# A change to a kernel

A Trainium2 kernel in raw Bass. Each change is traced through the code before it is run; then its result is given, and at the end why.

## The inputs

From the reference program:

~~~python
D_MODEL = 1024
BATCH = 1
SEQ = 512
DEPTH = 1
CHUNK = 64
HEAD_DIM = 64
SB_HEADS = 8
FOX_HEADS = 8
SB_WIDTH = SB_HEADS * HEAD_DIM
FOX_WIDTH = FOX_HEADS * HEAD_DIM
MIX_WIDTH = SB_WIDTH + FOX_WIDTH
FFN_HIDDEN = 2816
Q_BLOCK = 128
N_SUBLAYERS = 3
EPS = 1e-6
IN_COLS = 3 * SB_WIDTH + 4 * FOX_WIDTH + FOX_HEADS
kernel_name = 'hybrid_stickbreak_forgetting_macaron_block'
_drawn_inputs = setup_inputs
def setup_inputs(seed: int = 0) -> dict:
    key = jax.random.key(seed)
    ks = jax.random.split(key, 24)
    f32 = jnp.float32
    def nrm(k, shape, s):
        return jax.random.normal(k, shape, f32) * s
    def gain(k, shape):
        return 1.0 + 0.05 * jax.random.normal(k, shape, f32)
    d = D_MODEL
    return {
        'x': jax.random.normal(ks[0], (BATCH, SEQ, d), f32),
        'c': jax.random.normal(ks[1], (BATCH, d), f32),
        'w_ada': nrm(ks[2], (DEPTH, d, 3 * N_SUBLAYERS * d), 0.5 * d ** -0.5),
        'b_ada': nrm(ks[3], (DEPTH, 3 * N_SUBLAYERS * d), 0.02),
        'g_ffn1': gain(ks[4], (DEPTH, d)),
        'w_ffn1_up': nrm(ks[5], (DEPTH, d, 2 * FFN_HIDDEN), d ** -0.5),
        'w_ffn1_down': nrm(ks[6], (DEPTH, FFN_HIDDEN, d), FFN_HIDDEN ** -0.5),
        'g_mix': gain(ks[7], (DEPTH, d)),
        'w_in': nrm(ks[8], (DEPTH, d, IN_COLS), d ** -0.5),
        'b_forget': 2.0 + 0.5 * jax.random.normal(ks[9], (DEPTH, FOX_HEADS), f32),
        'g_fox_q': gain(ks[10], (DEPTH, HEAD_DIM)),
        'g_fox_k': gain(ks[11], (DEPTH, HEAD_DIM)),
        'g_sb_out': gain(ks[12], (DEPTH, SB_WIDTH)),
        'g_fox_out': gain(ks[13], (DEPTH, FOX_WIDTH)),
        'w_out': nrm(ks[14], (DEPTH, MIX_WIDTH, d), MIX_WIDTH ** -0.5),
        'g_ffn2': gain(ks[15], (DEPTH, d)),
        'w_ffn2_up': nrm(ks[16], (DEPTH, d, 2 * FFN_HIDDEN), d ** -0.5),
        'w_ffn2_down': nrm(ks[17], (DEPTH, FFN_HIDDEN, d), FFN_HIDDEN ** -0.5),
        'g_final': gain(ks[18], (d,)),
    }
def setup_inputs(seed=0):
    import zlib
    import numpy as np
    out = dict(_drawn_inputs(seed))
    spreads = {}
    factors = {'g_ffn1': 7.599,
     'g_mix': 3.992,
     'g_fox_q': 8.0,
     'g_fox_k': 8.0,
     'g_sb_out': 27.889,
     'g_fox_out': 42.478,
     'g_ffn2': 7.903}
    for name, (base, spread) in spreads.items():
        noise = np.random.default_rng([zlib.crc32(name.encode()), seed]).standard_normal(out[name].shape)
        drawn = base * np.exp(spread * noise) if base else spread * noise
        out[name] = __import__('jax').numpy.asarray(drawn.astype(out[name].dtype))
    for name, factor in factors.items():
        out[name] = (out[name] * factor).astype(out[name].dtype)
    return out
~~~

## The kernel

This version passes the check below. Parts that the changes do not touch are left out, as marked.

~~~python
from contextlib import ExitStack
import concourse.bass as bass
from concourse import mybir
ALU = mybir.AluOpType
ACT = mybir.ActivationFunctionType
F32 = mybir.dt.float32
F32R = mybir.dt.float32r
BF16 = mybir.dt.bfloat16
AX_X = mybir.AxisListType.X
EXP_LN_SET = "natural_log_exp_and_others"
P = 128
SEQ = 512
TB = SEQ // P
D = 1024
KC = D // P
FFN = 2816
FC = FFN // P
HD = 64
JOBS = 8
SBJ = 4
EPS = 1e-6
N_IDENT, N_CONSTS = 4, 15
NEG = -(2.0 ** 126)
WS = 1024
DOWN_PARTS = ((0, 8), (8, 8), (16, 6))
NAT_PARTS = ((0, 2), (2, 2), (4, 1), (5, 1)) + tuple((k, 2) for k in range(6, 22, 2))
NADA = 9 * KC
NBLOCK = 9
B_LOOP = 2
XR_BANK = (0, 1, 2, 3, 0, 1, 1, 3)
PIECES = ((1, 0), (1, 1), (0, 0), (0, 1))
SCALE_A, SCALE_B, SHIFT_A, SHIFT_B = range(4)
UP_BLOCKS = (FC - 2) // 4
DOWN_CHUNKS = (3, 3, 2, 0)
T_UP1 = 0
T_DOWN1 = T_UP1 + 2 * FC
T_MIX = T_DOWN1 + 3 * KC
N_MIX = 4 * 2 + 2 * JOBS + (JOBS - SBJ)
T_OUT = T_MIX + N_MIX
T_UP2 = T_OUT + KC
T_DOWN2 = T_UP2 + 2 * FC
N_TILES = T_DOWN2 + 2 * len(NAT_PARTS)
RAW = 4
SPLIT = 2
UNITS = (
# ... lines 46 to 51 left out
PT_BLOCKS = 13
ZERO_BLOCK = 11
def chunks():
    order = [(name[0], int(name[1])) for name in (
        "q0 k0 v0 q1 k1 q2 k2 v1 v2 q3 k3 q4 k4 q5 k5 g4 g5 v3 q6 k6 q7 k7 g6 g7").split()]
    out, tile = [], T_MIX
    for kind, n in order:
        out.append((kind, n, {"v": 0, "q": 0, "k": 1, "g": n % 2}[kind], tile))
        tile += 2 if kind == "v" else 1
    assert tile == T_MIX + N_MIX
    return out
CHUNKS = chunks()
PERIOD = ("StPaamUdamvbtDTxxLxE", "SmPdaabTvtUtEamxDL")
LAG_STAT, LAG_BANK, LAG_TILE = 4, 1, 5
BEHIND = 18
def halves_due(p):
    return int(4 + 2.05 * min(p + 1, 5) + 1.55 * min(max(p - 4, 0), 20) + 0.95 * max(p - 24, 0))
# ... lines 69 to 72 left out
    def emit(*step):
        steps.append(step)
        spent[0] += array.get(step[0], 0)
    def banks_of(c):
        return (0, 1) if CHUNKS[c][0] == "v" else (CHUNKS[c][2],)
    def move(force=False):
        if not chains or (chains[0][0][0] == "stat" and not force and spent[0] - since["chain"] < LAG_STAT):
            return
        stage = chains[0].pop(0)
        emit(*stage)
        since["chain"] = since[stage] = spent[0]
        if stage[0] == "scale" and norms[stage[1]][2] is not None:
            for b in banks_of(norms[stage[1]][2]):
                since[b] = spent[0]
        if not chains[0]:
            chains.pop(0)
    def tick(force=False):
        if evacs:
            for b in banks_of(evacs[0][1]):
                since[b] = spent[0]
            emit(*evacs.pop(0))
        move(force)
    def head_norm(kind, n, chunk=None):
        m = len(norms)
        norms.append((kind, n, chunk))
        chains.append([("square", m), ("stat", m), ("scale", m), ("part", m)])
# ... lines 99 to 103 left out
    def unread():
        return ([c for _, c in evacs]
                + [norms[chain[0][1]][2] for chain in chains
                   if chain[0][0] != "forget" and norms[chain[0][1]][2] is not None and chain[0][0] != "part"])
    def proj(force=True):
        c, part, half = queue[0]
# ... lines 110 to 140 left out
    def made_first(j):
        return ([("evac", c) for c, chunk in enumerate(CHUNKS) if chunk[0] in "qk" and chunk[1] == j < SBJ]
                + [("part", m) for m, norm in enumerate(norms) if norm[0] in "qk" and norm[1] == j])
    def split():
        for step in splits:
            emit(*step)
            since["tile", step[1]] = spent[0]
        splits.clear()
# ... lines 149 to 156 left out
        before = units[p - 1] if p else None
# ... lines 158 to 213 left out
STEPS, NORMS = mixer_steps()
# ... lines 215 to 217 left out
):
    ctx = ExitStack()
    with ctx:
        def sem(name):
            return ctx.enter_context(nc.semaphore(name))
        slab = ctx.enter_context(nc.sbuf_tensor("slab", [P, 207 * 256], F32))
        top = [0]
        def size(shape, dt):
            n = 2 if dt == BF16 else 4
            for s in shape[1:]:
                n *= s
            return -(-n // 32) * 32
        def at(name, shape, dt, offset):
            return nc.alloc_sbuf_tensor_at(name, shape, dt, offset=slab_base + offset)
        def keep(name, shape, dt=F32):
            t = at(name, shape, dt, top[0])
            top[0] += size(shape, dt)
            return t
# ... lines 236 to 240 left out
        ident = keep("ident", [P, P])
# ... lines 242 to 245 left out
        ones = keep("ones", [P, 1])
        rowsel_f = keep("rowsel_f", [HD, JOBS])
        rowsel = keep("rowsel", [HD, JOBS], F32R)
        vcol = keep("vcol", [P, P])
        ada = keep("ada", [P, NADA])
        amp = keep("amp", [P, KC])
        gate = keep("gate", [P, KC])
        cond = keep("cond", [P, KC])
        gq8 = keep("gq8", [P, 1])
        b_f = keep("b_f", [JOBS, 1])
        small = keep("small", [P, 32])
# ... lines 257 to 259 left out
        tmp = at("tmp", [P, 4, SEQ], F32, tmp_offset)
        ssum = keep("ssum", [P, SEQ])
# ... lines 262 to 265 left out
        region = top[0]
        hid_hi = at("hid_hi", [P, FC, SEQ], F32R, region)
        hid_lo = at("hid_lo", [P, FC, SEQ], F32R, region + FC * SEQ * 4)
        ada_w = at("ada_w", [P, 2, D], F32, region + 2 * FC * SEQ * 4)
        ada_acc = at("ada_acc", [P, D], F32, region + 2 * FC * SEQ * 4 + 2 * D * 4)
        xr_nat = at("xr_nat", [P, TB, D], F32, region)
        x_nat = at("x_nat", [P, TB, D], F32, region + TB * D * 4)
        xr = at("xr", [P, KC, SEQ], F32, region + TB * D * 4)
        vecs = at("vecs", [P, P], F32, region + 109056)
        ada_first = at("ada_first", [P, 4, KC, SEQ], F32, region + 2 * TB * D * 4)
        w2_hi = at("w2_hi", [P, SPLIT, WS], F32R, region)
        w2_lo = at("w2_lo", [P, SPLIT, WS], F32R, region + SPLIT * WS * 4)
# ... lines 278 to 303 left out
        bank = [ctx.enter_context(nc.psum_tensor(f"bank{i}", [P, SEQ], F32)) for i in range(8)]
        wf_zero = sem("wf_zero")
        piece_in = [[sem(f"piece{p}_in{n}") for n in range(KC // 2)] for p in range(4)]
        nat_sq, nat_ln, nat_rstd, xr_scaled = sem("nat_sq"), sem("nat_ln"), sem("nat_rstd"), sem("xr_scaled")
        xr_turned, xr_ready = sem("xr_turned"), sem("xr_ready")
        ada_red, amp_done = sem("ada_red"), sem("amp_done")
        rowsel_done, sq_zero = sem("rowsel_done"), sem("sq_zero")
        cond_e, cond_1, cond_r = sem("cond_e"), sem("cond_1"), sem("cond_r")
        vec_zero, vec_in, fbias_in, wf_in = sem("vec_zero"), sem("vec_in"), sem("fbias_in"), sem("wf_in")
# ... lines 313 to 323 left out
        xn_done, h_hi_done, h_done = sem("xn_done"), sem("h_hi_done"), sem("h_done")
        ada_mul, ada_col, ada_out, coef = sem("ada_mul"), sem("ada_col"), sem("ada_out"), sem("coef")
# ... lines 326 to 354 left out
        def col(row, n=1):
            return vcol[:, row:row + n]
        R_BADA, R_G = 0, (NADA, NADA + KC, NADA + 2 * KC)
        R_GO = NADA + 3 * KC
        R_C = R_GO + JOBS
        R_GQ, R_GK = R_C + KC, R_C + KC + 1
        def tile8(buf, slot, k=KC):
            return buf[:, slot, 0:WS].rearrange("p (k n) -> p k n", k=KC)[:, 0:k, :]
        def tile4(buf, slot):
            return buf[:, slot, :].rearrange("p (k n) -> p k n", k=4)
        def tile2(buf, slot):
            return buf[:, slot, :].rearrange("p (k n) -> p k n", k=2)
        def turned(u):
            if u in (0, 4):
                return [(u // 4, slice(3, 13, 3), slice(0, 4))]
            if u in (1, 3):
                return [(u // 3, slice(2, 9, 3), slice(0, 3)), (u // 3, slice(0, 1), slice(3, 4))]
            return [(0, slice(1, 5, 3), slice(0, 2)), (1, slice(1, 5, 3), slice(2, 4))]
        def blocks(b, which):
            return b[:].rearrange("p (b n) -> p b n", n=P)[:, which, :]
        def landed(t, r):
            return 4 * t + 16 - 4 * r
        def norm_of(what, j):
            return [n for n, e in enumerate(NORMS) if e[0:2] == (what, j)][0]
        def chunk_read(ci):
            what, n, _, _ = CHUNKS[ci]
            if what == "v":
                return v_ready, 2 * n + 2
            if what == "g":
                return g_copy, n - SBJ + 1
            if n < SBJ:
                return qk_ready, 2 * n + 1 + int(what == "k")
            return nrm_f32, norm_of(what, n) + 1
        def z_read(unit):
            return (d_ready, unit + 1) if unit < 5 * SBJ else (max_done, unit - 5 * SBJ + 1)
        def tile_used(t):
            half, n = divmod(t - T_DOWN2, len(NAT_PARTS))
            if half >= 0 and n == len(NAT_PARTS) - 1:
                return out_acc, TB * (half + 1)
            return w_used, t + 1 - max(half, 0)
        def stat_uses(until):
            n = 0
            for step in STEPS:
                n += step[0] in ("stat", "decay")
                if step == until:
                    return n
        block = ctx.enter_context(nc.Block())
        @block.gpsimd
        def _(pool):
            g = nc.gpsimd
            made = [0]
            def link(ins):
                made[0] += 1
                ins.then_inc(consts, 1)
                pool.wait_ge(consts, made[0])
            def select(buf, compare, fill, base, width):
                link(g.affine_select(out=buf[:], in_=buf[:], compare_op=compare, fill=fill, base=base,
                                     pattern=[[-1, width]], channel_multiplier=1))
# ... lines 413 to 432 left out
            for half in range(2):
                for n, (k0, nk) in enumerate(NAT_PARTS):
# ... lines 435 to 438 left out
                    g.tensor_tensor(tile, tile, gate_row[:, :, half * 512:(half + 1) * 512]
                                    .broadcast_to([P, nk, 512]), ALU.mult).then_inc(w_gated, 1)
                    pool.wait_ge(w_gated, len(NAT_PARTS) * half + n + 1)
        @block.sync
        def _(sp):
            def load_w(t, slot, dst, src):
                sp.wait_ge(w_lo_done, t - RAW + 1)
                sp.dma_start(dst, src).then_inc(w_in_sem[slot], 16)
            def load_up(ffn, base, f, j):
                for half in range(2):
                    load_w(base + 2 * f + half, 2 * j + half, tile8(w_raw, 2 * j + half),
                           up_v[ffn][:, :, bass.ds(f * P + half * FFN, P)])
            def load_up_first(n):
                c0 = n // 2 * P + n % 2 * FFN
                sp.dma_start(tile8(w_raw, n), up_v[0][:, :, c0:c0 + P]).then_inc(w_in_sem[n], 16)
            def load_ada(block, k):
                sp.wait_ge(ada_mul, KC * block + k + 7)
                sp.dma_start(ada_w[:, k % 2, :], ada_v[:, k, bass.ds(block * D, D)]).then_inc(ada_in[k % 2], 16)
            def load_piece(p):
                block, half = PIECES[p]
                c0 = block * D + half * SEQ
                for n in range(KC // 2):
                    sp.dma_start(ada_first[:, p, 2 * n:2 * n + 2, :], ada_v[:, 2 * n:2 * n + 2, c0:c0 + SEQ])\
                      .then_inc(piece_in[p][n], 16)
            for tb in range(TB):
                sp.dma_start(x_nat[:, tb, :], x[0, tb * P:(tb + 1) * P, :]).then_inc(x_in[tb], 16)
            load_piece(SCALE_A)
            load_piece(SCALE_B)
            load_piece(SHIFT_A)
            for n in range(4):
                load_up_first(n)
            load_piece(SHIFT_B)
            sp.dma_start(b_f[:], b_forget.rearrange("o h -> h o")).then_inc(fbias_in, 16)
            sp.dma_start(wf_raw[:], in_v[:, :, 7 * 512:7 * 512 + JOBS]).then_inc(wf_in, 16)
            sp.wait_ge(ada_mul, 3 * KC)
            with sp.Fori(0, UP_BLOCKS) as i:
                for q in range(4):
                    load_up(0, T_UP1, 4 * i + 2 + q, q % 2)
# ... lines 477 to 510 left out
            for t in range(TB):
                sp.wait_ge(y_half, t + 1)
                sp.wait_ge(y_done, t + 1)
                sp.dma_start(out[0, t * P:(t + 1) * P, :], y[:, t, :]).then_inc(stored, 16)
            sp.wait_ge(stored, 16 * TB)
        @block.tensor
        def _(pe):
            mm = nc.tensor.matmul
            def three(dst, wh, wl, xh, xl, start, stop, skip=False):
                mm(dst, wh, xh, start=start, stop=False, skip_group_check=skip)
                mm(dst, wh, xl, start=False, stop=False, skip_group_check=skip)
                return mm(dst, wl, xh, start=False, stop=stop, skip_group_check=skip)
            def split_ready(t):
                pe.wait_ge(w_lo_done, t + 1)
            def sum_squares(s):
                b = bank[3 if s == 2 else 6]
                pe.wait_ge(sq_added, (KC + 1) * s)
                mm(b[:], ones[:, 0:1].broadcast_to([P, P]), ssum[:], start=True, stop=False)
                pe.wait_ge(sq_done, KC * s)
                mm(b[:], ones[:, 0:1].broadcast_to([P, P]), tmp_a[:, 1, :], start=False, stop=True)\
                    .then_inc(sum_done, 1)
            def scale_row(k):
                if k % 2 == 0:
                    pe.wait_ge(piece_in[SCALE_A][k // 2], 16)
                last = mm(bank[4][:], cond[:, k:k + 1].broadcast_to([P, P]), ada_first[:, SCALE_A, k, :],
                          start=k == 0, stop=k == KC - 1)
                if k == KC - 1:
                    last.then_inc(ada_col, 1)
            def piece_columns(p):
                pe.wait_ge(ada_mul, KC * p)
                for j in range(4):
                    last = mm(bank[4 + p][:, j:j + 1], ada_acc[:, p % 2 * SEQ + j * P:p % 2 * SEQ + (j + 1) * P],
                              ones[:], start=True, stop=True)
                last.then_inc(ada_col, 1)
            def ada_turn(products, read):
                pe.wait_ge(ada_mul, products)
                pe.wait_ge(ada_out, read)
                for j in range(KC):
                    last = nc.tensor.transpose(bank[4 + j // 4][:, j % 4 * P:(j % 4 + 1) * P],
                                               ada_acc[:, j * P:(j + 1) * P], ident[:])
                last.then_inc(ada_col, 1)
            def warm(n):
                for _ in range(n):
                    mm(bank[6][:].rearrange("p (b n) -> p b n", n=P), ident_bf[:],
                       ident_bf[:].rearrange("p (o n) -> p o n", o=1).broadcast_to([P, 4, P]), start=True, stop=True)
            def turn_x(k):
                if k >= 4:
                    pe.wait_ge(x_upd, k - 3)
                for tb in range(TB):
                    if k == 0:
                        pe.wait_ge(x_in[tb], 16)
                    last = nc.tensor.transpose(bank[k % 4][:, tb * P:(tb + 1) * P],
                                               x_nat[:, tb, k * P:(k + 1) * P], ident[:])
                    if k == 0 and tb < TB - 1:
                        warm(3)
                last.then_inc(x_turned, 1)
            def turn_xr(k):
                if k < 4:
                    pe.wait_ge(x_upd, k + 5)
                else:
                    pe.wait_ge(xr_ready, k - 3 if k < 6 else k)
                for tb in range(TB):
                    if k == 0:
                        pe.wait_ge(xr_scaled, tb + 1)
                    last = nc.tensor.transpose(bank[XR_BANK[k]][:, tb * P:(tb + 1) * P],
                                               xr_nat[:, tb, k * P:(k + 1) * P], ident[:])
                last.then_inc(xr_turned, 1)
# ... lines 578 to 581 left out
            pe.wait_ge(vec_in, 16 * 11)
            nc.tensor.transpose(bank[7][:, 0:P], vecs[:], ident[:]).then_inc(vec_turned, 1)
            turn_x(4)
            turn_x(5)
            warm(4)
            pe.wait_ge(cond_ready, 1)
            for k in range(KC):
                scale_row(k)
                if k < 2:
                    turn_x(k + 6)
                else:
                    turn_xr(k - 2)
            warm(8)
            pe.wait_ge(consts, N_CONSTS)
            piece_columns(SCALE_B)
            warm(16)
            piece_columns(SHIFT_A)
            def tile_chunk(base, n, k, hi2, lo2):
                hi, lo = (w_hi, w_lo) if n < SPLIT else (hi2, lo2)
                if k == 0:
                    split_ready(base + n)
                return three(bank[2 * (n % 2) + n // 2][:], tile8(hi, n % 2)[:, k, :], tile8(lo, n % 2)[:, k, :],
                             h_hi[:, k, :], h_lo[:, k, :], k == 0, k == KC - 1)
            def first_tiles(base, k, hi2, lo2):
                for n in range(4):
                    last = tile_chunk(base, n, k, hi2, lo2)
                    if k == KC - 1:
                        last.then_inc(w_used, 1)
            def first_pair(f, k):
                pe.wait_ge(h_done, k + 1)
                for n in (2 * f, 2 * f + 1):
                    last = tile_chunk(T_UP1, n, k, w2_hi, w2_lo)
                    if k == KC - 1:
                        last.then_inc(w_used, 1)
            pe.wait_ge(xr_ready, 5)
            for k in range(4):
                first_pair(0, k)
                if k < 2:
                    turn_xr(6 + k)
            pe.wait_ge(xr_ready, KC)
            for k in range(4):
                first_pair(1, k)
            piece_columns(SHIFT_B)
            for f in range(2):
                for k in range(4, KC):
                    first_pair(f, k)
            def up_pair(base, f, j, hid0):
                for half in range(2):
                    split_ready(base + 2 * f + half)
                    if half == 0:
                        pe.wait_ge(hid_f32, hid0 + f - 1)
                    for k in range(KC):
                        last = three(bank[2 * half + j][:], tile8(w_hi, half)[:, k, :], tile8(w_lo, half)[:, k, :],
                                     h_hi[:, k, :], h_lo[:, k, :], k == 0, k == KC - 1)
                    last.then_inc(w_used, 1)
            with pe.Fori(0, UP_BLOCKS) as i:
                for q in range(4):
                    up_pair(T_UP1, 4 * i + 2 + q, q % 2, 0)
                ada_turn(KC * i + 4 * KC, i + 4)
            pe.wait_ge(hid_done, FC - 1)
            with pe.Fori(0, 2) as i:
                for j in range(4):
                    n = 4 * i + j
                    pe.wait_ge(x_upd, n + KC - 1)
                    for part, (k0, nk) in enumerate(DOWN_PARTS):
# ... lines 647 to 653 left out
                                         part == 0 and k == 0, k0 + k == FC - 1)
                        last.then_inc(w_used, 1)
                        if j == 3 and part == 0:
                            ada_turn(KC * i + (UP_BLOCKS + 4) * KC, i + 4 + UP_BLOCKS)
            sum_squares(1)
            pe.wait_ge(wf_split, 1)
            pe.wait_ge(ada_out, NBLOCK + 2)
            for k in range(KC):
                pe.wait_ge(h_done, KC + k + 1)
# ... lines 663 to 796 left out
            def start_with_x(tb, half):
                for b in range(4):
                    mm(bank[4 * half + tb][:, b * P:(b + 1) * P], xT[:, 4 * half + b, tb * P:(tb + 1) * P], ident[:],
                       start=b == 0, stop=False, skip_group_check=True)
# ... lines 801 to 832 left out
        def _(act):
# ... lines 834 to 856 left out
            def square_nat(tb):
                act.wait_ge(x_in[tb], 16)
                a((tmp_a if tb % 2 == 0 else tmp_b)[:].rearrange("p b n -> p (b n)"), x_nat[:, tb, :], ACT.Square,
                  accum_out=small[:, 16 + tb:17 + tb]).then_inc(nat_sq, 1)
            def keep_x(k):
                act.wait_ge(x_turned, k + 1)
                a(xT[:, k, :], bank[k % 4][:], ACT.Copy).then_inc(x_upd, 1)
# ... lines 864 to 867 left out
            act.wait_ge(nat_sq, TB)
            a(small[:, 20:24], small[:, 16:20], ACT.Ln, bias=EPS, scale=1.0 / D).then_inc(nat_ln, 1)
            act.wait_ge(nat_ln, 1)
            a(small[:, 20:24], small[:, 20:24], ACT.Exp, scale=-0.5).then_inc(nat_rstd, 1)
            keep_x(0)
            act.wait_ge(vec_turned, 1)
            a(vcol[:], bank[7][:, 0:P], ACT.Copy).then_inc(vec_cols, 1)
            act.wait_ge(vec_cols, 1)
            a(cond[:], col(R_C, KC), ACT.Exp, scale=-1.0).then_inc(cond_e, 1)
            for k in range(1, KC):
                keep_x(k)
            def make_rstd(s):
                act.wait_ge(sum_done, s)
                a(rstd[:], bank[3 if s == 2 else 6][:], ACT.Ln, bias=EPS, scale=1.0 / D).then_inc(ln_done, 1)
                act.wait_ge(ln_done, s)
                a(rstd[:], rstd[:], ACT.Exp, scale=-0.5).then_inc(rstd_done, 1)
            def make_h_chunk(s, k):
                n = KC * s + k
                act.wait_ge(xn_done, n + 1)
                a(h_hi[:, k, :], tmp[:, k % 4, :], ACT.Identity,
                  bias=ada[:, 3 * KC * s + k:3 * KC * s + k + 1]).then_inc(h_hi_done, 1)
            def make_h(s):
                for k in range(KC):
                    make_h_chunk(s, k)
                    if s == 2 and k == 0:
                        split_first(T_UP2 + 3, w3_hi)
            def split_first(t, hi):
                act.wait_ge(w_in_sem[t % RAW], landed(t, t % RAW))
                a(hi[:, t % SPLIT, :], w_raw[:, t % RAW, :], ACT.Copy).then_inc(w_hi_done, 1)
            def keep_xr(k):
                act.wait_ge(xr_turned, k + 1)
                if k == 0:
                    act.wait_ge(x_turned, KC)
                a(xr[:, k, :], bank[XR_BANK[k]][:], ACT.Copy).then_inc(xr_ready, 1)
            def split_up(n):
                act.wait_ge(w_in_sem[n], 16)
                if n == 2:
                    act.wait_ge(xr_turned, KC)
                a((w_hi if n < 2 else w2_hi)[:, n % SPLIT, :], w_raw[:, n, :], ACT.Copy).then_inc(w_hi_done, 1)
            def h_first(k):
                act.wait_ge(ada_out, 3 if k < 4 else 4)
                act.wait_ge(amp_done, 1 if k < 4 else 2)
                a(h_hi[:, k, :], xr[:, k, :], ACT.Identity, bias=ada[:, k:k + 1], scale=amp[:, k:k + 1])\
                    .then_inc(h_hi_done, 1)
                if k >= 4:
                    act.wait_ge(h_done, k - 3)
                a(tmp[:, k % 4, :], xr[:, k, :], ACT.Identity, bias=ada[:, k:k + 1], scale=amp[:, k:k + 1])\
                    .then_inc(xn_done, 1)
            def silu_first(f):
                act.wait_ge(w_used, 2 * f + 1)
                act.wait_ge(h_done, KC)
                a(tmp_a[:, f, :], bank[f][:], ACT.Silu).then_inc(silu_done, 1)
            for k in range(6):
                keep_xr(k)
            split_up(0)
            h_first(0)
            split_up(1)
            h_first(1)
            keep_xr(6)
            h_first(2)
            keep_xr(7)
            h_first(3)
            split_up(2)
            split_up(3)
            def up_chunk(base, f, j, hid0):
                for half in range(2):
                    t = base + 2 * f + half
                    split_hi(t + SPLIT, half, (2 * j + half + SPLIT) % RAW)
                    if half == 0:
                        a(tmp_a[:, j, :], bank[j][:], ACT.Silu).then_inc(silu_done, 1)
                hidden_high(f, j, hid0)
            def hidden_high(f, j, hid0):
                act.wait_ge(hid_f32, hid0 + f + 1)
                a(hid_hi[:, bass.ds(f, 1), :], tmp_b[:, j:j + 1, :], ACT.Copy).then_inc(hid_hi_done, 1)
            nc.scalar.preload_act_table_set("silu_and_others")
            for k in range(4, KC):
# ... lines 944 to 1125 left out
            def square_out(half, tb):
                n = TB * half + tb
                act.wait_ge(out_acc, n + 1)
                if n >= 2:
                    act.wait_ge(ssq_done, n - 1)
                a(tmp_b[:, tb % 2, :], bank[n][:], ACT.Square, accum_out=small[:, 16 + n:17 + n]).then_inc(ssq_done, 1)
# ... lines 1132 to 1147 left out
        def _(dve):
            v = nc.vector
            def split_lo(t, slot=None, raw=None):
                s = t % SPLIT if slot is None else slot
                r = t % RAW if raw is None else raw
                dve.wait_ge(w_hi_done, t + 1)
                v.tensor_tensor(w_lo[:, s, :], w_raw[:, r, :], w_hi[:, s, :].bitcast(F32), ALU.subtract)\
                    .then_inc(w_lo_done, 1)
            v.memset(vecs[:], 0.0).then_inc(vec_zero, 1)
            for buf in (wf_hi, wf_lo):
                v.memset(buf[:].bitcast(F32), 0.0).then_inc(wf_zero, 1)
            def ada_product(k, source, products):
                if k == 0:
                    ins = v.tensor_scalar(ada_acc[:], source, cond[:, 0:1], None, ALU.mult)
                else:
                    dve.wait_ge(ada_mul, products)
                    ins = v.scalar_tensor_tensor(ada_acc[:], source, cond[:, k:k + 1], ada_acc[:], ALU.mult, ALU.add)
                ins.then_inc(ada_mul, 1)
            def piece_product(p, k):
                c0 = p % 2 * SEQ
                if k % 2 == 0:
                    dve.wait_ge(piece_in[p][k // 2], 16)
                if k == 0:
                    ins = v.tensor_scalar(ada_acc[:, c0:c0 + SEQ], ada_first[:, p, 0, :], cond[:, 0:1], None, ALU.mult)
                else:
                    dve.wait_ge(ada_mul, KC * (p - 1) + k)
                    ins = v.scalar_tensor_tensor(ada_acc[:, c0:c0 + SEQ], ada_first[:, p, k, :], cond[:, k:k + 1],
                                                 ada_acc[:, c0:c0 + SEQ], ALU.mult, ALU.add)
                ins.then_inc(ada_mul, 1)
            def scale_diagonal():
                dve.wait_ge(ada_col, 1)
                v.tensor_tensor(ssum[:].rearrange("p (j n) -> p j n", n=P), bank[4][:].rearrange("p (j n) -> p j n", n=P),
                                ident[:].rearrange("p (o n) -> p o n", o=1).broadcast_to([P, 4, P]), ALU.mult)\
                    .then_inc(ada_red, 1)
                dve.wait_ge(ada_red, 1)
                v.tensor_reduce(small[:, 24:28], ssum[:].rearrange("p (j n) -> p j n", n=P), AX_X, ALU.add)\
                    .then_inc(ada_red, 1)
                dve.wait_ge(ada_red, 2)
                v.tensor_tensor(ada[:, KC:KC + 4], small[:, 24:28], vcol[:, KC:KC + 4], ALU.add).then_inc(ada_out, 1)
            def piece_sum(p):
                block, half = PIECES[p]
                c0 = block * KC + half * 4
                dve.wait_ge(ada_col, p + 1)
                v.tensor_tensor(ada[:, c0:c0 + 4], bank[4 + p][:, 0:4], vcol[:, c0:c0 + 4], ALU.add).then_inc(ada_out, 1)
            def first_amp(half):
                dve.wait_ge(ada_out, half + 1)
                v.scalar_tensor_tensor(amp[:, 4 * half:4 * half + 4], ada[:, KC + 4 * half:KC + 4 * half + 4], 1.0,
                                       vcol[:, R_G[0] + 4 * half:R_G[0] + 4 * half + 4], ALU.add, ALU.mult)\
                    .then_inc(amp_done, 1)
            def block_product(block, k):
                dve.wait_ge(ada_in[k % 2], 64 * block + 16 * (k // 2) - 112)
                ada_product(k, ada_w[:, k % 2, :], KC * block + KC + k)
            def ada_sum(block, columns):
                dve.wait_ge(ada_col, columns)
                for half in range(2):
                    v.tensor_reduce(small[:, 16 + 4 * half:20 + 4 * half],
                                           bank[4 + half][:].rearrange("p (j n) -> p j n", n=P), AX_X, ALU.add).then_inc(ada_red, 1)
                dve.wait_ge(ada_red, 2 * columns - 6)
                v.tensor_tensor(ada[:, bass.ds(KC * block, KC)], small[:, 16:24], vcol[:, bass.ds(KC * block, KC)], ALU.add)\
                    .then_inc(ada_out, 1)
            def coefficients(s):
                dve.wait_ge(ada_out, 3 * s + 4)
                v.scalar_tensor_tensor(amp[:], ada[:, (3 * s + 1) * KC:(3 * s + 2) * KC], 1.0, col(R_G[s], KC),
                                       ALU.add, ALU.mult).then_inc(coef, 1)
                dve.wait_ge(coef, s)
            def x_normed(s, k):
                n = KC * s + k
                if k >= 4:
                    dve.wait_ge(h_done, n - 3)
                v.scalar_tensor_tensor(tmp[:, k % 4, :], xT[:, k, :], amp[:, k:k + 1], rstd[:], ALU.mult, ALU.mult)\
                    .then_inc(xn_done, 1)
            def h_low(n):
                s, k = divmod(n, KC)
                dve.wait_ge(h_hi_done, n + 1)
                v.scalar_tensor_tensor(h_lo[:, k, :], tmp[:, k % 4, :], ada[:, 3 * KC * s + k:3 * KC * s + k + 1],
                                       h_hi[:, k, :].bitcast(F32), ALU.add, ALU.subtract).then_inc(h_done, 1)
            def split_first_lo(t, hi, lo):
                dve.wait_ge(w_hi_done, t + 1)
                v.tensor_tensor(lo[:, t % SPLIT, :], w_raw[:, t % RAW, :], hi[:, t % SPLIT, :].bitcast(F32),
                                ALU.subtract)\
                    .then_inc(w_lo_done, 1)
            def normed(s):
                dve.wait_ge(rstd_done, s)
                for k in range(KC):
                    x_normed(s, k)
                    if k:
                        h_low(KC * s + k - 1)
                    if s == 2 and k == 1:
                        split_first_lo(T_UP2 + 3, w3_hi, w3_lo)
                h_low(KC * s + KC - 1)
            def split_up(n):
                dve.wait_ge(w_hi_done, n + 1)
                hi, lo = (w_hi, w_lo) if n < 2 else (w2_hi, w2_lo)
                v.tensor_tensor(lo[:, n % SPLIT, :], w_raw[:, n, :], hi[:, n % SPLIT, :].bitcast(F32), ALU.subtract)\
                    .then_inc(w_lo_done, 1)
            def h_low_first(k):
                dve.wait_ge(h_hi_done, k + 1)
                dve.wait_ge(xn_done, k + 1)
                v.tensor_tensor(h_lo[:, k, :], tmp[:, k % 4, :], h_hi[:, k, :].bitcast(F32), ALU.subtract)\
                    .then_inc(h_done, 1)
            def hidden_first(f):
                dve.wait_ge(silu_done, f + 1)
                dve.wait_ge(w_used, 2 * f + 2)
                v.tensor_tensor(tmp_b[:, f, :], tmp_a[:, f, :], bank[2 + f][:], ALU.mult).then_inc(hid_f32, 1)
            def hidden_low(f, j, hid0):
                dve.wait_ge(hid_hi_done, hid0 + f + 1)
                v.tensor_tensor(hid_lo[:, bass.ds(f, 1), :], tmp_b[:, j:j + 1, :],
                                hid_hi[:, bass.ds(f, 1), :].bitcast(F32), ALU.subtract).then_inc(hid_done, 1)
            dve.wait_ge(cond_e, 1)
            v.tensor_scalar(cond[:], cond[:], 1.0, None, ALU.add).then_inc(cond_1, 1)
            dve.wait_ge(cond_1, 1)
            v.reciprocal(cond[:], cond[:]).then_inc(cond_r, 1)
            dve.wait_ge(cond_r, 1)
            dve.wait_ge(vec_cols, 1)
            v.tensor_tensor(cond[:], cond[:], col(R_C, KC), ALU.mult).then_inc(cond_ready, 1)
            dve.wait_ge(nat_rstd, 1)
            for tb in range(TB):
# ... lines 1265 to 1267 left out
            v.tensor_copy(rowsel[:], rowsel_f[:]).then_inc(rowsel_done, 1)
            dve.wait_ge(cond_ready, 1)
            for k in range(KC):
                piece_product(SCALE_B, k)
            for k in range(4):
                piece_product(SHIFT_A, k)
            scale_diagonal()
            first_amp(0)
            piece_sum(SCALE_B)
            first_amp(1)
            for k in range(4, KC):
                piece_product(SHIFT_A, k)
            piece_sum(SHIFT_A)
            split_up(0)
            h_low_first(0)
            split_up(1)
            for k in range(1, 4):
                h_low_first(k)
            split_up(2)
            split_up(3)
            for k in range(KC):
                piece_product(SHIFT_B, k)
            piece_sum(SHIFT_B)
            for k in range(4, KC):
                h_low_first(k)
            split_lo(2 * SPLIT)
# ... lines 1294 to 1298 left out
            def hidden(base, f, j, hid0, first=False):
                dve.wait_ge(silu_done, hid0 + f + 1)
                dve.wait_ge(w_used, base + 2 * f + 2)
                if not first:
                    dve.wait_ge(hid_done, hid0 + f - 1)
                v.tensor_tensor(tmp_b[:, j, :], tmp_a[:, j, :], bank[2 + j][:], ALU.mult).then_inc(hid_f32, 1)
            with dve.Fori(0, UP_BLOCKS) as i:
                for q in range(4):
# ... lines 1307 to 1313 left out
            def start_squares(s):
                dve.wait_ge(hid_f32, FC)
                if s == 2:
                    dve.wait_ge(scan_done, 5 * SBJ)
                v.memset(tmp_a[:, 1, :], 0.0).then_inc(sq_zero, 1)
                v.memset(ssum[:], 0.0).then_inc(sq_added, 1)
            def add_squares(s, n, j):
                dve.wait_ge(sq_zero, s)
                dve.wait_ge(sq_done, n + KC * (s - 1))
                dve.wait_ge(sq_added, n + 1 + (KC + 1) * (s - 1))
                v.tensor_tensor(ssum[:], ssum[:], tmp_a[:, (j + 1) % 2, :], ALU.add).then_inc(sq_added, 1)
# ... lines 1325 to 1539 left out
_INS = ["x", "c", "w_ada", "b_ada", "g_ffn1", "w_ffn1_up", "w_ffn1_down", "g_mix", "w_in", "b_forget", "g_fox_q",
        "g_fox_k", "g_sb_out", "g_fox_out", "w_out", "g_ffn2", "w_ffn2_up", "w_ffn2_down", "g_final"]
_OUTS = [((1, SEQ, D), "float32")]
def kernel(**inputs):
# ... lines 1544 to 1549 left out
    for name in _INS:
        a = _np.ascontiguousarray(inputs[name])
        arrays[f"in_{name}_dram"] = a
        args.append(nc.dram_tensor(f"in_{name}_dram", a.shape, _mybir.dt.from_np(a.dtype), kind="ExternalInput").ap())
    for i, (shape, dtype) in enumerate(_OUTS):
        dt = _mybir.dt.from_np(_np.dtype(dtype))
        args.append(nc.dram_tensor(f"out_{i}_dram", shape, dt, kind="ExternalOutput").ap())
# ... lines 1557 to 1560 left out
~~~

## The check

Each version is built for the chip and then run in the instruction-level simulator with its race detector on. The run must end, and the outputs must be finite and agree with the reference within bounds. A version can fail by a data race, a semaphore race, a deadlock, NaN or inf, wrong values, a read of memory that it has not written, or a refusal by the build. The simulator fills memory that was never written with NaN and refuses most reads of bytes that still belong to an earlier tile. The race detector takes semaphore waits and drains, with what follows from them, as order. Queue order serves between TensorE's matmuls and transposes, except in the row-tile case below; on another engine it does not order a compute instruction's write after an earlier compute instruction's read, whatever the distance. It also counts as data races, when nothing orders them, two engines on one PSUM bank and 32-partition quadrant, reads included; two matmuls from different row tiles of one tiling mode into one bank and quadrant; and two Pool instructions in which different Q7 cores both read or both write the same 16 partitions, the cores being counted from each operand's start partition. A wait on an engine's compute instruction covers its earlier compute instructions. Most reads of SBUF or PSUM bytes last written under another tensor's name are refused, padding included.

## Change 1, to the kernel above

~~~diff
--- before.py
+++ after.py
@@ -28,7 +28,6 @@
 NBLOCK = 9
 B_LOOP = 2
 XR_BANK = (0, 1, 2, 3, 0, 1, 1, 3)
-PIECES = ((1, 0), (1, 1), (0, 0), (0, 1))
 SCALE_A, SCALE_B, SHIFT_A, SHIFT_B = range(4)
 UP_BLOCKS = (FC - 2) // 4
 DOWN_CHUNKS = (3, 3, 2, 0)
@@ -271,6 +270,7 @@
         xr_nat = at("xr_nat", [P, TB, D], F32, region)
         x_nat = at("x_nat", [P, TB, D], F32, region + TB * D * 4)
         xr = at("xr", [P, KC, SEQ], F32, region + TB * D * 4)
+        scale_line = at("scale_line", [P, 2, SEQ], F32, region + 2 * FC * SEQ * 4 + 3 * D * 4)
         vecs = at("vecs", [P, P], F32, region + 109056)
         ada_first = at("ada_first", [P, 4, KC, SEQ], F32, region + 2 * TB * D * 4)
         w2_hi = at("w2_hi", [P, SPLIT, WS], F32R, region)
@@ -306,6 +306,8 @@
         piece_in = [[sem(f"piece{p}_in{n}") for n in range(KC // 2)] for p in range(4)]
         nat_sq, nat_ln, nat_rstd, xr_scaled = sem("nat_sq"), sem("nat_ln"), sem("nat_rstd"), sem("xr_scaled")
         xr_turned, xr_ready = sem("xr_turned"), sem("xr_ready")
+        row_up, row_kept = sem("row_up"), sem("row_kept")
+        first_full = sem("first_full")
         ada_red, amp_done = sem("ada_red"), sem("amp_done")
         rowsel_done, sq_zero = sem("rowsel_done"), sem("sq_zero")
         cond_e, cond_1, cond_r = sem("cond_e"), sem("cond_1"), sem("cond_r")
@@ -452,11 +454,10 @@
                 c0 = n // 2 * P + n % 2 * FFN
                 sp.dma_start(tile8(w_raw, n), up_v[0][:, :, c0:c0 + P]).then_inc(w_in_sem[n], 16)
             def load_ada(block, k):
-                sp.wait_ge(ada_mul, KC * block + k + 7)
+                sp.wait_ge(ada_mul, KC * block + k - 1)
                 sp.dma_start(ada_w[:, k % 2, :], ada_v[:, k, bass.ds(block * D, D)]).then_inc(ada_in[k % 2], 16)
             def load_piece(p):
-                block, half = PIECES[p]
-                c0 = block * D + half * SEQ
+                c0 = (p < 2) * D + p % 2 * SEQ
                 for n in range(KC // 2):
                     sp.dma_start(ada_first[:, p, 2 * n:2 * n + 2, :], ada_v[:, 2 * n:2 * n + 2, c0:c0 + SEQ])\
                       .then_inc(piece_in[p][n], 16)
@@ -464,13 +465,14 @@
                 sp.dma_start(x_nat[:, tb, :], x[0, tb * P:(tb + 1) * P, :]).then_inc(x_in[tb], 16)
             load_piece(SCALE_A)
             load_piece(SCALE_B)
+            load_up_first(0)
             load_piece(SHIFT_A)
-            for n in range(4):
+            for n in range(1, 4):
                 load_up_first(n)
             load_piece(SHIFT_B)
             sp.dma_start(b_f[:], b_forget.rearrange("o h -> h o")).then_inc(fbias_in, 16)
             sp.dma_start(wf_raw[:], in_v[:, :, 7 * 512:7 * 512 + JOBS]).then_inc(wf_in, 16)
-            sp.wait_ge(ada_mul, 3 * KC)
+            sp.wait_ge(ada_mul, 2 * KC)
             with sp.Fori(0, UP_BLOCKS) as i:
                 for q in range(4):
                     load_up(0, T_UP1, 4 * i + 2 + q, q % 2)
@@ -529,17 +531,23 @@
                 pe.wait_ge(sq_done, KC * s)
                 mm(b[:], ones[:, 0:1].broadcast_to([P, P]), tmp_a[:, 1, :], start=False, stop=True)\
                     .then_inc(sum_done, 1)
-            def scale_row(k):
+            def scale_row(p, k):
                 if k % 2 == 0:
-                    pe.wait_ge(piece_in[SCALE_A][k // 2], 16)
-                last = mm(bank[4][:], cond[:, k:k + 1].broadcast_to([P, P]), ada_first[:, SCALE_A, k, :],
+                    pe.wait_ge(piece_in[p][k // 2], 16)
+                last = mm(bank[4 + p][:], cond[:, k:k + 1].broadcast_to([P, P]), ada_first[:, p, k, :],
                           start=k == 0, stop=k == KC - 1)
                 if k == KC - 1:
-                    last.then_inc(ada_col, 1)
-            def piece_columns(p):
-                pe.wait_ge(ada_mul, KC * p)
+                    last.then_inc(row_up, 1)
+            def scale_columns(p):
+                pe.wait_ge(row_kept, p + 1)
                 for j in range(4):
-                    last = mm(bank[4 + p][:, j:j + 1], ada_acc[:, p % 2 * SEQ + j * P:p % 2 * SEQ + (j + 1) * P],
+                    last = mm(bank[7 - 3 * p][:, j:j + 1], scale_line[0:1, p, j * P:(j + 1) * P], ones[0:1, :],
+                              start=True, stop=True)
+                last.then_inc(ada_col, 1)
+            def shift_columns(p):
+                pe.wait_ge(ada_mul, KC * (p - 1))
+                for j in range(4):
+                    last = mm(bank[4 + p - (p % 2) * 2][:, j:j + 1], ada_acc[:, p % 2 * SEQ + j * P:p % 2 * SEQ + (j + 1) * P],
                               ones[:], start=True, stop=True)
                 last.then_inc(ada_col, 1)
             def ada_turn(products, read):
@@ -583,19 +591,23 @@
             nc.tensor.transpose(bank[7][:, 0:P], vecs[:], ident[:]).then_inc(vec_turned, 1)
             turn_x(4)
             turn_x(5)
-            warm(4)
             pe.wait_ge(cond_ready, 1)
             for k in range(KC):
-                scale_row(k)
+                scale_row(SCALE_A, k)
                 if k < 2:
                     turn_x(k + 6)
                 else:
                     turn_xr(k - 2)
-            warm(8)
             pe.wait_ge(consts, N_CONSTS)
-            piece_columns(SCALE_B)
-            warm(16)
-            piece_columns(SHIFT_A)
+            for k in range(4):
+                scale_row(SCALE_B, k)
+                if k == 1:
+                    scale_columns(SCALE_A)
+            for k in range(6, KC):
+                turn_xr(k)
+            warm(4)
+            shift_columns(SHIFT_A)
+            scale_row(SCALE_B, 4)
             def tile_chunk(base, n, k, hi2, lo2):
                 hi, lo = (w_hi, w_lo) if n < SPLIT else (hi2, lo2)
                 if k == 0:
@@ -613,15 +625,16 @@
                     last = tile_chunk(T_UP1, n, k, w2_hi, w2_lo)
                     if k == KC - 1:
                         last.then_inc(w_used, 1)
-            pe.wait_ge(xr_ready, 5)
+            pe.wait_ge(xr_ready, KC)
             for k in range(4):
                 first_pair(0, k)
-                if k < 2:
-                    turn_xr(6 + k)
-            pe.wait_ge(xr_ready, KC)
+            for k in range(5, KC):
+                scale_row(SCALE_B, k)
             for k in range(4):
                 first_pair(1, k)
-            piece_columns(SHIFT_B)
+                if k == 0:
+                    scale_columns(SCALE_B)
+            shift_columns(SHIFT_B)
             for f in range(2):
                 for k in range(4, KC):
                     first_pair(f, k)
@@ -637,7 +650,7 @@
             with pe.Fori(0, UP_BLOCKS) as i:
                 for q in range(4):
                     up_pair(T_UP1, 4 * i + 2 + q, q % 2, 0)
-                ada_turn(KC * i + 4 * KC, i + 4)
+                ada_turn(KC * i + 3 * KC, i + 4)
             pe.wait_ge(hid_done, FC - 1)
             with pe.Fori(0, 2) as i:
                 for j in range(4):
@@ -654,7 +667,7 @@
                                          part == 0 and k == 0, k0 + k == FC - 1)
                         last.then_inc(w_used, 1)
                         if j == 3 and part == 0:
-                            ada_turn(KC * i + (UP_BLOCKS + 4) * KC, i + 4 + UP_BLOCKS)
+                            ada_turn(KC * i + (UP_BLOCKS + 3) * KC, i + 4 + UP_BLOCKS)
             sum_squares(1)
             pe.wait_ge(wf_split, 1)
             pe.wait_ge(ada_out, NBLOCK + 2)
@@ -883,7 +896,7 @@
                 a(rstd[:], rstd[:], ACT.Exp, scale=-0.5).then_inc(rstd_done, 1)
             def make_h_chunk(s, k):
                 n = KC * s + k
-                act.wait_ge(xn_done, n + 1)
+                act.wait_ge(xn_done, n)
                 a(h_hi[:, k, :], tmp[:, k % 4, :], ACT.Identity,
                   bias=ada[:, 3 * KC * s + k:3 * KC * s + k + 1]).then_inc(h_hi_done, 1)
             def make_h(s):
@@ -904,31 +917,37 @@
                 if n == 2:
                     act.wait_ge(xr_turned, KC)
                 a((w_hi if n < 2 else w2_hi)[:, n % SPLIT, :], w_raw[:, n, :], ACT.Copy).then_inc(w_hi_done, 1)
+            def keep_line(p):
+                act.wait_ge(row_up, p + 1)
+                a(scale_line[0:1, p, :], bank[4 + p][0:1, :], ACT.Copy).then_inc(row_kept, 1)
             def h_first(k):
-                act.wait_ge(ada_out, 3 if k < 4 else 4)
+                act.wait_ge(ada_out, 2 if k < 4 else 4)
                 act.wait_ge(amp_done, 1 if k < 4 else 2)
                 a(h_hi[:, k, :], xr[:, k, :], ACT.Identity, bias=ada[:, k:k + 1], scale=amp[:, k:k + 1])\
                     .then_inc(h_hi_done, 1)
                 if k >= 4:
                     act.wait_ge(h_done, k - 3)
-                a(tmp[:, k % 4, :], xr[:, k, :], ACT.Identity, bias=ada[:, k:k + 1], scale=amp[:, k:k + 1])\
-                    .then_inc(xn_done, 1)
+                if k:
+                    a(tmp[:, k % 4, :], xr[:, k, :], ACT.Identity, bias=ada[:, k:k + 1], scale=amp[:, k:k + 1])\
+                        .then_inc(xn_done, 1)
             def silu_first(f):
                 act.wait_ge(w_used, 2 * f + 1)
                 act.wait_ge(h_done, KC)
                 a(tmp_a[:, f, :], bank[f][:], ACT.Silu).then_inc(silu_done, 1)
             for k in range(6):
                 keep_xr(k)
+            keep_line(SCALE_A)
             split_up(0)
+            for k in range(6, KC):
+                keep_xr(k)
             h_first(0)
             split_up(1)
             h_first(1)
-            keep_xr(6)
             h_first(2)
-            keep_xr(7)
+            split_up(2)
             h_first(3)
-            split_up(2)
             split_up(3)
+            keep_line(SCALE_B)
             def up_chunk(base, f, j, hid0):
                 for half in range(2):
                     t = base + 2 * f + half
@@ -1170,39 +1189,27 @@
                 if k == 0:
                     ins = v.tensor_scalar(ada_acc[:, c0:c0 + SEQ], ada_first[:, p, 0, :], cond[:, 0:1], None, ALU.mult)
                 else:
-                    dve.wait_ge(ada_mul, KC * (p - 1) + k)
+                    dve.wait_ge(ada_mul, KC * (p - 2) + k)
                     ins = v.scalar_tensor_tensor(ada_acc[:, c0:c0 + SEQ], ada_first[:, p, k, :], cond[:, k:k + 1],
                                                  ada_acc[:, c0:c0 + SEQ], ALU.mult, ALU.add)
                 ins.then_inc(ada_mul, 1)
-            def scale_diagonal():
-                dve.wait_ge(ada_col, 1)
-                v.tensor_tensor(ssum[:].rearrange("p (j n) -> p j n", n=P), bank[4][:].rearrange("p (j n) -> p j n", n=P),
-                                ident[:].rearrange("p (o n) -> p o n", o=1).broadcast_to([P, 4, P]), ALU.mult)\
-                    .then_inc(ada_red, 1)
-                dve.wait_ge(ada_red, 1)
-                v.tensor_reduce(small[:, 24:28], ssum[:].rearrange("p (j n) -> p j n", n=P), AX_X, ALU.add)\
-                    .then_inc(ada_red, 1)
-                dve.wait_ge(ada_red, 2)
-                v.tensor_tensor(ada[:, KC:KC + 4], small[:, 24:28], vcol[:, KC:KC + 4], ALU.add).then_inc(ada_out, 1)
-            def piece_sum(p):
-                block, half = PIECES[p]
-                c0 = block * KC + half * 4
-                dve.wait_ge(ada_col, p + 1)
-                v.tensor_tensor(ada[:, c0:c0 + 4], bank[4 + p][:, 0:4], vcol[:, c0:c0 + 4], ALU.add).then_inc(ada_out, 1)
+            def piece_sum(order, c0, b):
+                dve.wait_ge(ada_col, order)
+                v.tensor_tensor(ada[:, c0:c0 + 4], bank[b][:, 0:4], vcol[:, c0:c0 + 4], ALU.add).then_inc(ada_out, 1)
             def first_amp(half):
-                dve.wait_ge(ada_out, half + 1)
+                dve.wait_ge(ada_out, 2 * half + 1)
                 v.scalar_tensor_tensor(amp[:, 4 * half:4 * half + 4], ada[:, KC + 4 * half:KC + 4 * half + 4], 1.0,
                                        vcol[:, R_G[0] + 4 * half:R_G[0] + 4 * half + 4], ALU.add, ALU.mult)\
                     .then_inc(amp_done, 1)
             def block_product(block, k):
                 dve.wait_ge(ada_in[k % 2], 64 * block + 16 * (k // 2) - 112)
-                ada_product(k, ada_w[:, k % 2, :], KC * block + KC + k)
+                ada_product(k, ada_w[:, k % 2, :], KC * block + k)
             def ada_sum(block, columns):
                 dve.wait_ge(ada_col, columns)
                 for half in range(2):
                     v.tensor_reduce(small[:, 16 + 4 * half:20 + 4 * half],
                                            bank[4 + half][:].rearrange("p (j n) -> p j n", n=P), AX_X, ALU.add).then_inc(ada_red, 1)
-                dve.wait_ge(ada_red, 2 * columns - 6)
+                dve.wait_ge(ada_red, 2 * columns - 8)
                 v.tensor_tensor(ada[:, bass.ds(KC * block, KC)], small[:, 16:24], vcol[:, bass.ds(KC * block, KC)], ALU.add)\
                     .then_inc(ada_out, 1)
             def coefficients(s):
@@ -1242,7 +1249,10 @@
                     .then_inc(w_lo_done, 1)
             def h_low_first(k):
                 dve.wait_ge(h_hi_done, k + 1)
-                dve.wait_ge(xn_done, k + 1)
+                if k:
+                    dve.wait_ge(xn_done, k)
+                else:
+                    dve.wait_ge(first_full, 1)
                 v.tensor_tensor(h_lo[:, k, :], tmp[:, k % 4, :], h_hi[:, k, :].bitcast(F32), ALU.subtract)\
                     .then_inc(h_done, 1)
             def hidden_first(f):
@@ -1268,26 +1278,29 @@
             v.tensor_copy(rowsel[:], rowsel_f[:]).then_inc(rowsel_done, 1)
             dve.wait_ge(cond_ready, 1)
             for k in range(KC):
-                piece_product(SCALE_B, k)
-            for k in range(4):
                 piece_product(SHIFT_A, k)
-            scale_diagonal()
+            piece_sum(1, KC, 7)
             first_amp(0)
-            piece_sum(SCALE_B)
-            first_amp(1)
-            for k in range(4, KC):
-                piece_product(SHIFT_A, k)
-            piece_sum(SHIFT_A)
             split_up(0)
+            piece_sum(2, 0, 6)
+            dve.wait_ge(amp_done, 1)
+            dve.wait_ge(ada_out, 2)
+            dve.wait_ge(xr_ready, 1)
+            v.tensor_scalar(tmp[:, 0, :], xr[:, 0, :], amp[:, 0:1], ada[:, 0:1], ALU.mult, ALU.add).then_inc(first_full, 1)
             h_low_first(0)
             split_up(1)
-            for k in range(1, 4):
-                h_low_first(k)
+            h_low_first(1)
+            h_low_first(2)
             split_up(2)
+            for k in range(3):
+                piece_product(SHIFT_B, k)
+            h_low_first(3)
             split_up(3)
-            for k in range(KC):
+            piece_sum(3, KC + 4, 4)
+            first_amp(1)
+            for k in range(3, KC):
                 piece_product(SHIFT_B, k)
-            piece_sum(SHIFT_B)
+            piece_sum(4, 4, 5)
             for k in range(4, KC):
                 h_low_first(k)
             split_lo(2 * SPLIT)
~~~

### Trace

1. The hunks in order.
 - `PIECES` removed; `load_piece` uses `c0 = (p < 2) * D + p % 2 * SEQ`.
 - `scale_line` [P,2,SEQ] F32 is new, at region + 2·FC·SEQ·4 + 3·D·4. Semaphores `row_up`, `row_kept`, `first_full` are new.
 - SP: `load_ada` threshold drops by 8; `load_up_first(0)` moves before SHIFT_A; the wait becomes `2 * KC`.
 - PE: `scale_row(p,k)` on bank 4+p; `scale_columns` on banks 7 and 4; `shift_columns` on banks 6 and 5; the order changes; `ada_turn` product counts drop by 8.
 - ACT: `make_h_chunk` waits `xn_done` n; `keep_line`; `h_first(0)` no longer writes `tmp`.
 - DVE: SCALE_B products and the diagonal are removed; `piece_sum(order,c0,b)`; DVE writes `tmp[:,0]`; counts are shifted.

2. Piece columns: p=0 gives 1024, p=1 1536, p=2 0, p=3 512. The old `PIECES` gave the same values.

3. `scale_line` bytes: 2·22·512·4 = 90112, plus 12288 = 102400, length 4096, so 102400..106496 from region. `ada_w` is 90112..98304 and `ada_acc` 98304..102400, so it starts where `ada_acc` ends. `vecs` begins at 109056. `ada_first` starts at 2·4·1024·4 = 32768, with each piece 8·512·4 = 16384: p0 32768..49152, p1 ..65536, p2 ..81920, p3 ..98304. No overlap with `scale_line` among the printed tensors. `vecs` is already allocated there, so space holds. `ada_w` shares bytes with SHIFT_B's piece, 81920..98304.

4. `ada_mul` counts. SHIFT_A: `KC * (p - 2) + k` = k with p=2, first eight increments. SHIFT_B: p=3 gives 8+k. The total is 16, so block 2's products run 17..24. `block_product` waits `KC*block + k`: block 2, k=1 wants 17, correct. `load_ada` wants 8·block+k−1: block 2, k=0 wants 15, formerly 23 of 24, the same offset. That load overwrites `ada_w[:,0]`, bytes 90112..94208, which is SHIFT_B chunks 4 and 5. Chunk 5 is product 14 of 16, covered by 15. k=1 wants 16 and covers chunks 6 and 7. SP also waits `2 * KC` before the loop. `shift_columns` waits 8 and 16. `ada_turn` at i=0 wants 24, which is block 2 complete. Down phase: (5+3)·8 = 64 at i=0, for block 7, as 8·(7+1). Consistent.

5. `ada_col` order on PE: scale A (1), SHIFT_A (2), scale B (3), SHIFT_B (4). DVE's `piece_sum` calls use orders 1,2,3,4 with (KC, bank 7), (0, 6), (KC+4, 4), (4, 5). `scale_columns(0)` writes 7−0=7, `scale_columns(1)` 7−3=4. `shift_columns(2)` writes 4+2−0=6, `shift_columns(3)` 4+3−2=5. The banks match. `ada_out` still reaches 4. `ada_red` loses two: `2*columns − 8` with columns 5 for the first block gives 2, that block's two reduces. Before it was 4 with two prior increments. Consistent.

6. `amp`: `first_amp(0)` waits `ada_out` 1, `first_amp(1)` waits 3. `h_first` with k<4 waits `ada_out` 2 and `amp_done` 1, reading ada[0:4] and amp[0:4]; k≥4 waits 4 and 2.

7. PSUM banks. Bank 4 holds row A; ACT reads it in `keep_line(SCALE_A)` after `row_up` 1. PE rewrites bank 4 in `scale_columns(1)` after `row_kept` 2, which covers the first read. Bank 5 holds row B, read by ACT before `row_kept` 2; `shift_columns(3)` follows that wait on PE. Bank 7: `vecs` turned, read by ACT before `vec_cols`; PE writes it after `row_kept` 1, later on ACT. Bank 6: `warm(4)` precedes `shift_columns(SHIFT_A)` on the same queue, and DVE reads after `ada_col` 2. Are there later warms while DVE reads bank 6? None is printed after it. Bank 7's DVE read waits for `ada_col` 1, and nothing on PE writes bank 7 afterwards in the printed lines. Later `ada_turn` writes banks 4 and 5 after `ada_out` 4.

8. Row groups: `scale_columns` uses K=1 stationary `scale_line[0:1,…]` and `ones[0:1,:]`, partition 0, output 128 partitions × 1 column. A neighbouring full-row matmul targets other banks: `scale_row(SCALE_B)` is on bank 5, `first_pair(1,…)` on banks 1 and 3. K=1 could be a 32-row tile, but different banks leave no row-tile conflict; within bank 7 the four matmuls share one row tile. Bank 4 earlier held the full-row row A, finished before `row_up`. Bank 7's earlier transpose is finished before `vec_turned`. Each column matmul uses start=True on one column; earlier columns keep their data, as only bits clear. Operands are fp32, both in SBUF, legal.

9. The value: column of `cond` broadcast × piece gives the summed row on every partition, partition 0 kept; transposing by K=1 with 1.0 gives out[m,0] = line[m]. The old diagonal gave the same. ACT reads PSUM [0:1] and writes fp32 SBUF, legal.

10. Accumulation on bank 5, SCALE_B k=0..7: start only at k=0. Between k=3 and k=5 other matmuls touch banks 7, 6 and 0..3. `turn_xr(6)` and `turn_xr(7)` use XR_BANK 1 and 3. Bank 5 is untouched, so the group is intact.

11. `turn_xr` order: in the scale loop k=2..7 gives `turn_xr(0..5)`, then 6 and 7. `turn_xr(6)` waits `xr_ready` 6 and `turn_xr(7)` waits 7. Bank 1 for xr 6 was last read by `keep_xr(5)`, count 6. Bank 3 for xr 7 was last read by `keep_xr(3)`, within 7. ACT: `keep_xr` 0..5, `keep_line(A)`, `split_up(0)`, `keep_xr` 6, 7. `keep_line(A)` waits `row_up` 1, from scale_row(A,7), issued by PE before `turn_xr(5)` without needing ACT beyond earlier keeps. `split_up(0)` needs only a DMA. PE at `scale_columns(A)` waits `row_kept` 1. No cycle.

12. `xr` overlap: `xr` at 16384..32768 aliases `x_nat`; `keep_xr(0)` waits `x_turned` 8. DVE's scaled copies read `x_nat` (lines left out) before `xr_scaled`, waited by PE. `w2_hi` at region 0..8192 and `w2_lo` 8192..16384 alias `xr_nat`; `split_up(2)` waits `xr_turned` 8, and PE reaches that before first_pair. On DVE `split_up(2)` follows `w_hi_done` 3.

13. ACT and DVE order for deadlock. ACT: `h_first(0)` needs ada_out 2 and amp_done 1; then split_up(1), h 1, 2, split_up(2), h 3, split_up(3), keep_line(B), then h 4... DVE: SHIFT_A products, sum 1, amp, split_up(0) needs `w_hi_done` 1 (ACT before h_first), sum 2 needs PE's `shift_columns(SHIFT_A)`, which follows `turn_xr(7)` needing `keep_xr(6)` — before h_first(0) on ACT. Then DVE h_low 0, split_up(1), h 1, 2, split_up(2), three SHIFT_B products, h 3, split_up(3), sum 3. Sum 3 needs scale_columns(B), needing row B k=7 after `first_pair(0,0..3)`: h_done 4 and w_lo_done 2, both earlier on DVE. It also follows `first_pair(1,0)`, needing w_lo_done 4, from split_up(3) before sum 3. `row_kept` 2 comes from ACT after split_up(3). Then sum 4 needs `shift_columns`, after first_pair(1,3). All resolve.

14. DVE writes `tmp[:,0]` with tensor_scalar, two [P,1] fp32 scalars, waiting amp_done 1, ada_out 2, xr_ready 1. `tmp` earlier users: tmp_a and tmp_b views may alias `tmp` (declaration left out). `square_nat` writes on ACT precede `nat_sq`, then `nat_rstd`, awaited by DVE. `h_first(4)` writes `tmp[:,0]` after h_done 1. Closed.

15. `xn_done` is one lower: `h_low_first(k)` waits k, and k=1 is the first increment. For s≥1, x_normed's increment for n raises the count to n, so `make_h_chunk` waiting n is right: 7 before, n=8 the eighth. Other `xn_done` waits printed: none.

16. Rounding: h_hi is computed by ACT as fma(x, scale, bias) rounded to F32R, while the full chunk 0 on DVE is mult then add. The difference is fp32 rounding only, taken up in h_lo. Harmless.

17. SP order: `load_up_first(0)` earlier; slot semaphores unchanged at 16. Does any other load alias w_raw? That declaration is left out.

18. Removed waits: `scale_diagonal` used `ssum` and `small[:,24:28]`; `start_squares` memsets `ssum` before use, and small's columns are rewritten by `square_out`. The old SCALE_B products wrote `ada_acc[:, 512:]` first; now SHIFT_B is its first writer, and k=0 overwrites. The old rewrite of `ada_acc` needed PE reads ended; now SHIFT_A and SHIFT_B use separate halves. Block 2's first product overwrites both after `ada_col` 4 seen by DVE.

19. `scale_line` bytes, aliasing later users such as mixer tensors (lines left out): reads by PE end before `ada_col` 3, which DVE awaits. `hid_lo` ends at 90112, below it.

20. Weighing. The riskiest new access is `scale_columns(SCALE_B)` overwriting bank 4 after ACT's read, closed by `pe.wait_ge(row_kept, p + 1)`. Next is DVE's `tmp[:, 0, :]`, closed by its three waits and `first_full`. Every counter shift agrees with its increments on the printed lines, and no cycle appears. The forecast is that the version passes; the remaining doubt lies in left-out declarations near `scale_line` and `w_raw`.

Verdict before the run: it passes the check (chance of passing: 83 in 100).

### Result

The version passed the check. It also gave the right result on a Trainium2 chip.

## Why change 1 passed

A near version failed with a semaphore race:

~~~text
SemaphoreRace: DVE (I-6114) waits for semaphore $161 xn_done >= 1, which can be met by DVE (I-6111) (incremented it to 1) and also by Activation (I-4705) (incremented it to 2), Activation (I-4709) (incremented it to 3), Activation (I-4716) (incremented it to 4): on hardware the wait may pass after either.
~~~

From that version to this one:

~~~diff
--- before.py
+++ after.py
@@ -308,4 +308,5 @@
         xr_turned, xr_ready = sem("xr_turned"), sem("xr_ready")
         row_up, row_kept = sem("row_up"), sem("row_kept")
+        first_full = sem("first_full")
         ada_red, amp_done = sem("ada_red"), sem("amp_done")
         rowsel_done, sq_zero = sem("rowsel_done"), sem("sq_zero")
@@ -896,5 +897,5 @@
             def make_h_chunk(s, k):
                 n = KC * s + k
-                act.wait_ge(xn_done, n + 1)
+                act.wait_ge(xn_done, n)
                 a(h_hi[:, k, :], tmp[:, k % 4, :], ACT.Identity,
                   bias=ada[:, 3 * KC * s + k:3 * KC * s + k + 1]).then_inc(h_hi_done, 1)
@@ -1249,5 +1250,8 @@
             def h_low_first(k):
                 dve.wait_ge(h_hi_done, k + 1)
-                dve.wait_ge(xn_done, k + 1)
+                if k:
+                    dve.wait_ge(xn_done, k)
+                else:
+                    dve.wait_ge(first_full, 1)
                 v.tensor_tensor(h_lo[:, k, :], tmp[:, k % 4, :], h_hi[:, k, :].bitcast(F32), ALU.subtract)\
                     .then_inc(h_done, 1)
@@ -1283,5 +1287,5 @@
             dve.wait_ge(ada_out, 2)
             dve.wait_ge(xr_ready, 1)
-            v.tensor_scalar(tmp[:, 0, :], xr[:, 0, :], amp[:, 0:1], ada[:, 0:1], ALU.mult, ALU.add).then_inc(xn_done, 1)
+            v.tensor_scalar(tmp[:, 0, :], xr[:, 0, :], amp[:, 0:1], ada[:, 0:1], ALU.mult, ALU.add).then_inc(first_full, 1)
             h_low_first(0)
             split_up(1)
~~~

The change moves the full-precision copy of chunk 0 from ACT to DVE: `if k:` leaves ACT writing `tmp` only for chunks 1 to 7. The rule that decides the case, shown by the message and among the check's failures, is that an increment which a `wait_ge` did not count, and which could help meet it in place of a counted one, must be ordered after that wait or after the increments that it counted.

In the near version DVE's `tensor_scalar` into `tmp[:, 0, :]` incremented `xn_done`, as ACT's `h_first` did for later chunks. The message has DVE I-6114 waiting for `xn_done >= 1`, met by DVE I-6111 or by ACT I-4705, I-4709, I-4716; likely `h_low_first(0)`, that `tensor_scalar` and `h_first(1)` to `h_first(3)`. Nothing holds ACT until DVE has counted, so an ACT increment could release the subtraction before chunk 0 is written. The Trainium skill's VectorE page says that queue order does not make a same-engine read-after-write safe.

Here `dve.wait_ge(first_full, 1)` has one possible producer. For chunks 1 to 7 `xn_done` is counted by ACT alone, 1 to 7, and `dve.wait_ge(xn_done, k)` matches. `x_normed` for n = 8 raises it to 8, so `act.wait_ge(xn_done, n)` is right. Before the change ACT made all eight increments, so one counter was safe. The near version on a chip: not run.

The trace in hindsight. The forecast was right. Steps 14, 15 and 20 carry it: `first_full` guards `tmp[:, 0, :]`, and the shifted `xn_done` thresholds are recounted correctly. None asks whether two engines could meet one wait with no order between them, the fault of the near version.

Step 7 is false in "nothing on PE writes bank 7 afterwards in the printed lines": the printed `start_with_x` writes `bank[4 * half + tb]`, which is bank 7 for half 1 and tb 3, though its calls are left out. Step 10 is false in "Between k=3 and k=5 other matmuls touch banks 7, 6 and 0..3": bank 7 is written after k=1, before k=2; between k=3 and k=5 the banks are 6 and 0 to 3. Step 18 is false in "small's columns are rewritten by `square_out`": it writes columns 16 to 23, not 24 to 27.

Steps 12, 14, 17 and 19 met left-out lines; the pass settles their aliasing doubts for the check, and the right chip result agrees.

To carry over. When one of several counted writes moves to another engine, ask of each wait on that counter whether the other engine's increments could meet it first, and give the moved write its own semaphore if so. Then recount every threshold on the old counter.
